# A change to a kernel

A Trainium2 kernel in Tile. Each change is traced through the code before it is run; then its result is given, and at the end why.

## The inputs

From the reference program:

~~~python
D_MODEL = 2048
BATCH = 1
SEQ = 256
DEPTH = 1
D_MIX = 2 * D_MODEL
D_ATTN = D_MODEL // 1
D_SSM = D_MIX - D_ATTN
N_HEADS = 16
HEAD_DIM = D_ATTN // N_HEADS
N_KV_HEADS = 4
Q_PER_KV = N_HEADS // N_KV_HEADS
KV_DIM = N_KV_HEADS * HEAD_DIM
CMP_LEN = 32
CMP_STRIDE = 16
CMP_HIDDEN = 256
SEL_BLOCK = 64
N_SEL = 16
WINDOW = 512
Q_BLOCK = 128
SSM_HEAD_DIM = 64
SSM_HEADS = D_SSM // SSM_HEAD_DIM
SSM_GROUPS = 4
SSM_STATE = 128
SSM_CONV = 4
SSM_CHUNK = 256
D_CONV_CH = D_SSM + 2 * SSM_GROUPS * SSM_STATE
D_FF = 5632
FFN_CONV = 3
IN_SIZES = (D_SSM, D_CONV_CH, SSM_HEADS, D_ATTN, KV_DIM, KV_DIM, KV_DIM, KV_DIM, KV_DIM, KV_DIM, 3 * N_HEADS)
D_IN = D_SSM + D_CONV_CH + SSM_HEADS + D_ATTN + 6 * KV_DIM + 3 * N_HEADS
NORM_EPS = 1e-6
NEG_INF = -1e30
FORCE_SCORE = 1e4
kernel_name = 'hymba_ssd_nsa_convffn_block'
_drawn_inputs = setup_inputs
def setup_inputs(seed: int = 0) -> dict:
    key = jax.random.key(seed)
    ks = jax.random.split(key, 24)
    nrm = lambda k, shape, s: jax.random.normal(k, shape, jnp.float32) * s
    gain = lambda k, shape: 1.0 + 0.02 * jax.random.normal(k, shape, jnp.float32)
    dt0 = jnp.exp(jax.random.uniform(ks[5], (DEPTH, SSM_HEADS), jnp.float32, np.log(1e-3), np.log(1e-1)))
    return {
        'x': nrm(ks[0], (BATCH, SEQ, D_MODEL), 1.0),
        'mix_norm_w': gain(ks[1], (DEPTH, D_MODEL)),
        'w_in': nrm(ks[2], (DEPTH, D_MODEL, D_IN), D_MODEL ** -0.5),
        'ssm_conv_w': nrm(ks[3], (DEPTH, SSM_CONV, D_CONV_CH), SSM_CONV ** -0.5),
        'ssm_conv_b': nrm(ks[4], (DEPTH, D_CONV_CH), 0.01),
        'ssm_dt_bias': dt0 + jnp.log(-jnp.expm1(-dt0)),
        'ssm_a_log': jnp.log(jax.random.uniform(ks[6], (DEPTH, SSM_HEADS), jnp.float32, 1.0, 16.0)),
        'ssm_d': 1.0 + 0.1 * jax.random.normal(ks[7], (DEPTH, SSM_HEADS), jnp.float32),
        'ssm_norm_w': gain(ks[8], (DEPTH, D_SSM)),
        'cmp_pos_k': nrm(ks[9], (DEPTH, CMP_LEN, HEAD_DIM), 0.1),
        'cmp_w1_k': nrm(ks[10], (DEPTH, CMP_LEN * HEAD_DIM, CMP_HIDDEN), (CMP_LEN * HEAD_DIM) ** -0.5),
        'cmp_w2_k': nrm(ks[11], (DEPTH, CMP_HIDDEN, HEAD_DIM), CMP_HIDDEN ** -0.5),
        'cmp_pos_v': nrm(ks[12], (DEPTH, CMP_LEN, HEAD_DIM), 0.1),
        'cmp_w1_v': nrm(ks[13], (DEPTH, CMP_LEN * HEAD_DIM, CMP_HIDDEN), (CMP_LEN * HEAD_DIM) ** -0.5),
        'cmp_w2_v': nrm(ks[14], (DEPTH, CMP_HIDDEN, HEAD_DIM), CMP_HIDDEN ** -0.5),
        'attn_norm_w': gain(ks[15], (DEPTH, D_ATTN)),
        'w_out': nrm(ks[16], (DEPTH, D_MIX, D_MODEL), D_MIX ** -0.5),
        'ffn_norm_w': gain(ks[17], (DEPTH, D_MODEL)),
        'w_up': nrm(ks[18], (DEPTH, D_MODEL, 2 * D_FF), D_MODEL ** -0.5),
        'ffn_conv_w': nrm(ks[19], (DEPTH, FFN_CONV, 2 * D_FF), FFN_CONV ** -0.5),
        'ffn_conv_b': nrm(ks[20], (DEPTH, 2 * D_FF), 0.01),
        'w_down': nrm(ks[21], (DEPTH, D_FF, D_MODEL), D_FF ** -0.5),
        'final_norm_w': gain(ks[22], (D_MODEL,)),
    }
def setup_inputs(seed=0):
    import zlib
    import numpy as np
    out = dict(_drawn_inputs(seed))
    spreads = {}
    factors = {'ssm_conv_b': 7.616,
     'ssm_norm_w': 5.418,
     'cmp_pos_k': 8.0,
     'attn_norm_w': 5.035,
     'ffn_norm_w': 4.984,
     'ffn_conv_b': 8.0,
     'final_norm_w': 2.827}
    for name, (base, spread) in spreads.items():
        noise = np.random.default_rng([zlib.crc32(name.encode()), seed]).standard_normal(out[name].shape)
        drawn = base * np.exp(spread * noise) if base else spread * noise
        out[name] = __import__('jax').numpy.asarray(drawn.astype(out[name].dtype))
    for name, factor in factors.items():
        out[name] = (out[name] * factor).astype(out[name].dtype)
    return out
~~~

## The kernel

This version passes the check below. Parts that the changes do not touch are left out, as marked.

~~~python
import math
from collections import deque
from contextlib import ExitStack
import concourse.bass as bass
import concourse.tile as tile
from concourse import mybir
from concourse.masks import make_identity
from concourse._compat import with_exitstack
F32 = mybir.dt.float32
F32R = mybir.dt.float32r
AF = mybir.ActivationFunctionType
ALU = mybir.AluOpType
AX = mybir.AxisListType
P = 128
D = 2048
L = 256
NT = 2
DFF = 5632
NK = D // P
NH = 16
NG = 4
NCMP = 15
NHID = 256
NSH = 32
EPS = 1e-6
AHEAD, LOADS, FIRST_LOADS, WARM = 3, 7, 3, 22
RAWS, SPLITS, LATE = 4, 4, 4
R_SSM = 1.5
RATE = {"b": 2, "c": 2, "dt": 2, "x": 2, "ck": 1, "cv": 1, "q": 1.45, "z": 1.45}
PLAN = "b0 b1 c0 c1 x0 dt x1 x2 x3 x4 x5 x6 x7 kc0 kc1 vc0 vc1 ks0+ks1|ck vs kw0+kw1|cv vw " \
       "q0 q1 q2 q3 z0 z1 q4 q5 z2 z3 q6 q7 z4 z5 z6 z7"
NEG = -1e30
SCALE = 128 ** -0.5
C_Z, C_XS, C_B, C_C, C_DT, C_Q = 0, 2048, 4096, 4608, 5120, 5152
C_KC, C_VC, C_KS, C_VS, C_KW, C_VW, C_GL = 7200, 7712, 8224, 8736, 9248, 9760, 10272
# ... lines 36 to 42 left out
):
    nc = tc.nc
    x, out = x[0], out[0]
    w_in, w_out, w_up, w_down = w_in[0], w_out[0], w_up[0], w_down[0]
    const = ctx.enter_context(tc.tile_pool(name="const", bufs=1))
    gp = ctx.enter_context(tc.tile_pool(name="gp", bufs=1))
    stage = ctx.enter_context(tc.tile_pool(name="stage", bufs=3))
    tmp = ctx.enter_context(tc.tile_pool(name="tmp", bufs=2))
    mmp = ctx.enter_context(tc.tile_pool(name="mmp", bufs=4, space=bass.MemoryType.PSUM))
    auxp = ctx.enter_context(tc.tile_pool(name="auxp", bufs=4, space=bass.MemoryType.PSUM))
    dram = ctx.enter_context(tc.tile_pool(name="dram", bufs=1, space=bass.MemoryType.DRAM))
    def big(slot, shape, dtype, name):
        return gp.tile(shape, dtype, tag=f"G{slot}", name=name)
    def wide(slot, shape, dtype, name):
        return gp.tile(shape, dtype, tag=f"H{slot}", name=name)
    def mm_bank():
        return mmp.tile([P, 512], F32, tag="mm", name="mm")
    def aux_bank():
        return auxp.tile([P, 512], F32, tag="aux", name="aux")
    def t256(tag, bufs=2):
        return tmp.tile([P, L], F32, tag=tag, name=tag, bufs=bufs)
    class Pinned:
        def __init__(self, eng):
            self.eng = eng
        def __getattr__(self, name):
            fn = getattr(self.eng, name)
            if not pin:
                return fn
            return lambda *a, **kw: tc.keep_in_program_order(fn(*a, **kw))
    pin = []
    V, A, T = Pinned(nc.vector), Pinned(nc.scalar), nc.tensor
    def split(hi, lo, src):
        A.activation(hi, src, AF.Copy)
        V.tensor_tensor(lo, src, hi.bitcast(F32), op=ALU.subtract)
    def split_scaled(hi, lo, src, col):
        A.activation(hi, src, AF.Copy, scale=col)
        V.scalar_tensor_tensor(lo, src, col, hi.bitcast(F32), op0=ALU.mult, op1=ALU.subtract)
    xin = []
    for t in range(NT):
        for hf in range(2):
# ... lines 83 to 87 left out
    ident = const.tile([P, P], F32, name="ident")
    make_identity(nc, ident)
    sqrt_set = const.tile([P, 1], F32, name="sqrt_set")
    V.memset(sqrt_set, 1.0)
    eps_t = const.tile([P, 1], F32, name="eps_t")
    V.memset(eps_t, EPS)
    tri = const.tile([P, P], F32, name="tri")
    nc.gpsimd.memset(tri, 1.0)
    nc.gpsimd.affine_select(tri, tri, pattern=[[1, P]], compare_op=ALU.is_ge, fill=0.0, base=0, channel_multiplier=-1)
    t31 = const.tile([P, 1], F32, name="t31")
# ... lines 98 to 100 left out
    for t in range(NT):
        ns = t + 1
        d_ = const.tile([P, 16 + 256 * ns], F32, name=f"dm{t}")
# ... lines 104 to 111 left out
    ones = const.tile([P, 1], F32, name="ones")
    nc.gpsimd.memset(ones, 1.0)
    def load_sqrt(src):
        A.activation(sqrt_set, src, AF.Sqrt)
    load_sqrt(sqrt_set)
    def rsqrt_parts(ssq, n, name, more=None):
        v = const.tile([P, n], F32, name=f"{name}_v")
        r = const.tile([P, n], F32, name=f"{name}_r")
        q = const.tile([P, n], F32, name=f"{name}_q")
        A.activation(r, ssq, AF.Sqrt, bias=eps_t if more is None else more, scale=1.0 / D)
        V.tensor_scalar(v, ssq, 1.0 / D, EPS if more is None else more, op0=ALU.mult, op1=ALU.add)
        V.reciprocal(r, r)
        if n == 1:
            V.scalar_tensor_tensor(q, r, v, r, op0=ALU.mult, op1=ALU.mult)
        else:
            V.tensor_tensor(q, r, r, op=ALU.mult)
            V.tensor_tensor(q, q, v, op=ALU.mult)
        V.tensor_scalar(q, q, -0.5, 1.5, op0=ALU.mult, op1=ALU.add)
        return r, q
    def rsqrt_mean(ssq, n, name):
        r, q = rsqrt_parts(ssq, n, name)
        V.tensor_tensor(r, r, q, op=ALU.mult)
        return r
    hc = [wide(i, [P, 4, 2, L], F32R, f"hcat{i}") for i in range(4)]
    hcat = lambda k: hc[k // 4][:, k % 4]
    mixc = const.tile([P, NK], F32, name="mixc")
    def norm_x():
        ps = aux_bank()
# ... lines 140 to 144 left out
        parts = []
        for t in range(NT):
            part = const.tile([P, 3], F32, name=f"xsq{t}")
# ... lines 148 to 155 left out
        for t in range(NT):
            tot = const.tile([P, 1], F32, name=f"xss{t}")
# ... lines 158 to 162 left out
    def split_x(ks):
        for k in ks:
            ps = aux_bank()
            c = (k % 8) * P
            for t in range(NT):
                T.transpose(ps[:, t * P:(t + 1) * P], xin[2 * t + k // 8][:, c:c + P], ident)
            split_scaled(hcat(k)[:, 0], hcat(k)[:, 1], ps[:, 0:256], mixc[:, k:k + 1])
    prm = const.tile([P, 584], F32, name="prm")
    O_CW, O_CB, O_SN, O_AN, O_FN, O_PK, O_PV, O_FW, O_FB = 0, 96, 120, 136, 152, 168, 200, 232, 496
    pcol = lambda i: prm[:, i:i + 1]
    dtb = const.tile([NSH, 1], F32, name="dtb")
    nA = const.tile([NSH, 1], F32, name="nA")
    drow = const.tile([P, NSH], F32, name="drow")
    dcol = const.tile([P, NK], F32, name="dcol")
# ... lines 177 to 179 left out
        def prow(srcs):
            pt = big(24 + len(prow_specs), [P, P], F32, f"prow{len(prow_specs)}")
            r = 0
            for s_ in srcs:
                nc.sync.dma_start(pt[r:r + s_.shape[0], :], s_)
                r += s_.shape[0]
            prow_specs.append((pt, r))
# ... lines 187 to 208 left out
    steps = []
    aux = deque()
    def tick(n):
        while n > 0 and aux:
            try:
                next(aux[0])
                n -= 1
            except StopIteration:
                aux.popleft()
    def drain():
        while aux:
            tick(1)
    def exhaust(gen):
        for _ in gen:
            pass
    def capture(fn, *a, **kw):
        k = len(steps)
        fn(*a, **kw)
        sub = steps[k:]
        del steps[k:]
        return sub
    def interleave(a, b):
        for s_, t_ in zip(a, b):
            steps.extend((s_, t_))
    class Step:
        pass
    def add_chunk(pieces, nk, ncol, mm, post=None, ticks=2, pre=None):
        kh = nk // 2
        for hf in range(2):
            s = Step()
            def load(hf=hf, s=s):
                raw = stage.tile([P, 1024], F32, tag="raw", name="raw", bufs=RAWS)
                s.raw = raw[:, :kh * ncol].rearrange("p (k c) -> p k c", k=kh)
                for dst, src in pieces(s.raw, hf * kh, kh):
                    nc.sync.dma_start(dst, src)
            def prep_hi(s=s):
                hi = stage.tile([P, 1024], F32R, tag="hi", name="whi", bufs=SPLITS)
                hv = hi[:, :kh * ncol].rearrange("p (k c) -> p k c", k=kh)
                A.activation(hv, s.raw, AF.Copy)
                s.w = [hv]
            def prep_lo(s=s):
                lo = stage.tile([P, 1024], F32R, tag="lo", name="wlo", bufs=SPLITS)
                lv = lo[:, :kh * ncol].rearrange("p (k c) -> p k c", k=kh)
                V.tensor_tensor(lv, s.raw, s.w[0].bitcast(F32), op=ALU.subtract)
                s.w.append(lv)
# ... lines 254 to 260 left out
            steps.append(s)
    def chan_pair(src, k_of, evac, nk=NK, ticks=2, pre=None):
        st = {}
        for kk in range(0, nk, 8):
            def mm(hf, w, kk=kk):
                hv, lv = w
                if kk == 0 and hf == 0:
                    st["ps"] = [mm_bank(), mm_bank()]
                ks = [(kl, kk + hf * 4 + kl) for kl in range(4)]
                for kl, k in ks:
                    for c in range(2):
                        T.matmul(st["ps"][c], hv[:, kl, c * P:(c + 1) * P], k_of(k), start=(k == 0), stop=False)
                for c in range(2):
                    for kl, k in ks:
                        T.matmul(st["ps"][c][:, 256:512], lv[:, kl, c * P:(c + 1) * P], k_of(k)[:, 0, :],
                                 start=False, stop=(k == nk - 1))
            def post():
                for c in range(2):
                    evac(c, st["ps"][c])
            add_chunk(lambda rv, k0, n, kk=kk: [(rv, src[(kk + k0) * P:(kk + k0 + n) * P, :].rearrange("(k p) c -> p k c", p=P))],
                      8, 256, mm, post if kk + 8 == nk else None, ticks, pre if kk == 0 else None)
    def join(ps, scale=None, out_=None):
        rt = t256("rt")
        u = t256("u") if out_ is None else out_
        if scale is None:
            A.activation(rt, ps[:, 256:512], AF.Copy)
            V.tensor_tensor(u, ps[:, 0:256], rt, op=ALU.add)
        else:
            A.activation(rt, ps[:, 256:512], AF.Copy, scale=scale)
            V.scalar_tensor_tensor(u, ps[:, 0:256], scale, rt, op0=ALU.mult, op1=ALU.add)
        return u
    def tok_group(src, nk, act, evac, ticks=2):
        st = {}
        for kk in range(0, nk, 4):
            def mm(hf, w, kk=kk, ts=range(NT)):
                hv, lv = w
                if kk == 0 and hf == 0:
                    st["ps"] = [mm_bank() for _ in range(NT)]
                ks = [(kl, kk + hf * 2 + kl) for kl in range(2)]
                for t in ts:
                    for kl, k in ks:
                        for hl in range(2):
                            T.matmul(st["ps"][t], act(k)[:, hl, t * P:(t + 1) * P], hv[:, kl],
                                     start=(k == 0 and hl == 0), stop=False)
                for t in ts:
                    for kl, k in ks:
                        T.matmul(st["ps"][t], act(k)[:, 0, t * P:(t + 1) * P], lv[:, kl],
                                 start=False, stop=(k == nk - 1))
            def post():
                for t in range(NT):
                    evac(t, st["ps"][t])
            add_chunk(lambda rv, k0, n, kk=kk: [(rv, src[(kk + k0) * P:(kk + k0 + n) * P, :].rearrange("(k p) c -> p k c", p=P))],
                      4, 512, mm, post if kk + 4 >= nk else None, ticks)
        return st
    tokp = const.tile([P, NT, 112], F32, name="tokp")
# ... lines 316 to 318 left out
    acum_d = dram.tile([NSH, L], F32, name="acum_d")
    def dt_softplus(t80):
        dw = big(31, [NSH, 4, L], F32, "dtw")
        xb, m, z2, p_ = (dw[:, i] for i in range(4))
# ... lines 323 to 326 left out
        V.tensor_scalar(m, xb, 0.0, None, op0=ALU.max)
        A.activation(e, xb, AF.Abs)
        yield
        A.activation(e, e, AF.Exp, scale=-1.0)
        A.activation(nA, nA, AF.Exp)
        V.tensor_scalar(nA, nA, -1.0, None, op0=ALU.mult)
        V.tensor_scalar(z2, e, 2.0, None, op0=ALU.add)
        V.reciprocal(z2, z2)
        V.tensor_tensor(e, e, z2, op=ALU.mult)
        V.tensor_tensor(z2, e, e, op=ALU.mult)
# ... lines 337 to 344 left out
        V.scalar_tensor_tensor(p_, p_, 1.0, e, op0=ALU.add, op1=ALU.mult)
        V.scalar_tensor_tensor(m, p_, 2.0, m, op0=ALU.mult, op1=ALU.add)
        V.tensor_scalar(xb, m, nA, None, op0=ALU.mult)
        V.tensor_tensor_scan(e, ones_r, xb, 0.0, op0=ALU.mult, op1=ALU.add)
        A.dma_start(acum_d, e)
        yield
        ps = aux_bank()
# ... lines 352 to 360 left out
        V.tensor_scalar(gates, gates, 1.0, None, op0=ALU.add)
# ... lines 362 to 364 left out
    dst = {}
    def dt_mm(hf, w):
        hv, lv = w
        if hf == 0:
            dst["ps"] = mm_bank()
        for kl in range(8):
            k = hf * 8 + kl
            T.matmul(dst["ps"][0:80], hv[:, kl], hcat(k), start=(k == 0), stop=False)
            T.matmul(dst["ps"][0:80, 256:512], lv[:, kl], hcat(k)[:, 0], start=False, stop=(k == NK - 1))
    def dt_post():
        ps = dst["ps"]
        rt, u = t256("rt"), big(33, [P, L], F32, "t80")
        A.activation(rt[0:80], ps[0:80, 256:512], AF.Copy)
        V.tensor_tensor(u[0:80], ps[0:80, 0:256], rt[0:80], op=ALU.add)
        aux.append(dt_softplus(u))
    def dt_job():
        add_chunk(lambda rv, k0, n: [(rv[:, :, 0:32], w_in[k0 * P:(k0 + n) * P, C_DT:C_DT + 32].rearrange("(k p) c -> p k c", p=P)),
                              (rv[:, :, 32:80], w_in[k0 * P:(k0 + n) * P, C_GL:C_GL + 48].rearrange("(k p) c -> p k c", p=P))],
                  16, 80, dt_mm, dt_post)
    def conv_ssm(ps, i):
        u = join(ps)
        acc = t256("acc")
        A.activation(acc, u, AF.Identity, bias=pcol(O_CB + i), scale=pcol(O_CW + 72 + i))
        for j in range(1, 4):
            V.scalar_tensor_tensor(acc[:, j:], u[:, :L - j], pcol(O_CW + (3 - j) * 24 + i), acc[:, j:],
                                   op0=ALU.mult, op1=ALU.add)
        return acc
# ... lines 392 to 396 left out
        for st in range(2):
# ... lines 398 to 408 left out
    def bc_evac(which, g0):
        def evac(c, ps):
            g = g0 + c
            acc = conv_ssm(ps, 16 + which * 4 + g)
            A.activation(acc, acc, AF.Silu)
            split(bc[g][:, which, 0], bc[g][:, which, 1], acc)
            if which == 1:
                aux.append(cb_group(g))
        return evac
    xs = []
    xdt = []
    def make_xdt(i):
        xd = big(16 + i, [P, NT, 512], F32, f"xdt{i}")
        xdt.append(xd)
        for t in range(NT):
            ps = aux_bank()
            for j in range(4):
                T.transpose(ps[:, j * P:(j + 1) * P], xs[i][:, j, t * P:(t + 1) * P], ident)
            V.tensor_tensor(xd[:, t].rearrange("p (h e) -> p h e", e=64), ps.rearrange("p (h e) -> p h e", e=64),
                            dt_tok(t)[:, 8 * i:8 * i + 8].unsqueeze(2).to_broadcast([P, 8, 64]), op=ALU.mult)
            yield
# ... lines 430 to 467 left out
    blk_gen, kv_done, cmp_done = [], [], []
    def xs_evac(pr):
        def evac(c, ps):
            i = pr * 2 + c
            acc = conv_ssm(ps, i)
            if i % 4 == 0:
                xs.append(big(8 + i // 4, [P, 4, L], F32, f"xs{i // 4}"))
            A.activation(xs[i // 4][:, i % 4], acc, AF.Silu)
            if i % 4 == 3:
                ssm_gens.append(make_xdt(i // 4))
                aux.append(ssm_gens[-1])
            if i == 15:
                ssm_gens.append(ssm_heads())
                aux.append(ssm_gens[-1])
# ... lines 482 to 486 left out
    def kc_evac(which, g0):
        def evac(c, ps):
            g = g0 + c
            if g == 0:
                kcv[which] = big(31 + which, [P, NG, L], F32, f"kcv{which}")
            join(ps, out_=kcv[which][:, g])
            if g == 3:
                kv_done.append(which)
                if which == 0 or 0 in cmp_done:
                    queue_blocks(which)
        return evac
    blk = [None] * 4
    def queue_blocks(which):
        blk_gen.append(blocks(which))
        aux.appendleft(blk_gen[which])
    def blocks(which):
        pos = O_PK if which == 0 else O_PV
        kv = kcv[which].rearrange("p g (m b) -> p b g m", b=16)
        for qd in range(4):
            bt = big(12 + qd, [P, 8, 2, 60], F32R, f"blk{which}{qd}")
            blk[qd] = bt
            bf = tmp.tile([P, 512], F32, tag="w512", name="blkf", bufs=1)[:, 0:480].rearrange("p (b r) -> p b r", b=8)
# ... lines 509 to 514 left out
    def kx_evac(b, g0):
        def evac(c, ps):
            g = g0 + c
            if kcat[g] is None:
                kt = big(20 + g, [P, 2, 528], F32R, f"kcat{g}")
                V.memset(kt[:, :, 15:16].bitcast(F32), 0.0)
                kcat[g] = kt
            u = join(ps).rearrange("p (s k) -> p s k", s=2)
            dv_ = [kcat[g][:, hl, 16:528].rearrange("p (s b k) -> p s b k", s=2, b=2)[:, :, b] for hl in range(2)]
            split(dv_[0], dv_[1], u)
        return evac
    def cmp_job(which, w1, ticks):
        st = {}
        w1v = w1[0].rearrange("(o d) c -> d o c", d=P)
        for qd in range(4):
            def mm(hf, w, qd=qd):
                hv, lv = w
                if qd == 0 and hf == 0:
                    st["ps"] = aux_bank()
                for i in range(4):
                    pos = qd * 8 + hf * 4 + i
                    b_ = blk[qd][:, hf * 4 + i]
                    if pos == 0:
                        T.matmul(st["ps"][0:120, 0:256], b_, hv[:, i], start=True, stop=False)
                    T.matmul(st["ps"][0:60, 0:256], b_[:, 0], lv[:, i], start=False, stop=False)
                    if pos > 0:
                        T.matmul(st["ps"][0:120, 0:256], b_, hv[:, i], start=False, stop=(pos == 31))
            def post():
                aux.appendleft(cmp_tail(which, st["ps"]))
                cmp_done.append(which)
                if which == 0 and 1 in kv_done:
                    queue_blocks(1)
            add_chunk(lambda rv, k0, n, qd=qd: [(rv, w1v[:, qd * 8 + k0:qd * 8 + k0 + n, :])], 8, 256, mm,
                      post if qd == 3 else None, ticks, (lambda: exhaust(blk_gen[which])) if qd == 0 else None)
    def thrice(v):
        return v.unsqueeze(2).to_broadcast([P, v.shape[1], 3, NCMP])
    def places(v):
        return v.rearrange("p a (i k) -> p a i k", i=3)[:, :, :, 0:NCMP]
    def cmp_tail(which, ps1):
        w2 = tmp.tile([P, 2, P], F32, tag="w2", name="w2", bufs=1)
# ... lines 555 to 558 left out
        ps = aux_bank()
# ... lines 560 to 562 left out
        rt = t256("rt")[:, 0:120].rearrange("p (j r) -> p j r", j=2)
# ... lines 564 to 577 left out
        ps = aux_bank()
# ... lines 579 to 597 left out
    def v_evac(b):
        def evac(t, ps):
            if b == 0 and t == 0:
                for g_ in ssm_gens:
                    exhaust(g_)
            vt = big(16 + 2 * b + t, [P, 2, 512], F32R, f"v{b}{t}")
            split(vt[:, 0], vt[:, 1], ps)
            vv[b, t] = vt
        return evac
# ... lines 607 to 610 left out
    def attention(g):
# ... lines 612 to 614 left out
        nm = [tmp.tile([P, 4, 3], F32, tag=f"nm{t}", name=f"nm{t}", bufs=1) for t in range(NT)]
        sm = [tmp.tile([P, 4, 3], F32, tag=f"sm{t}", name=f"sm{t}", bufs=1) for t in range(NT)]
        slope = [2.0 ** (-0.5 * (4 * g + h + 1)) for h in range(4)]
        def scores(t, h):
            qh = q[h // 2][:, h % 2, :, t * P:(t + 1) * P]
            dstp = p0[:, h] if t == 0 else p1[h // 2][:, h % 2]
            for lo_, n in ((0, 272), (272, 256))[:t + 1]:
                ps = aux_bank()
                kh, kl = kcat[g][:, 0, lo_:lo_ + n], kcat[g][:, 1, lo_:lo_ + n]
                T.matmul(ps[:, :n], qh[:, 0], kh, start=True, stop=False)
                T.matmul(ps[:, :n], qh[:, 0], kl, start=False, stop=False)
                T.matmul(ps[:, :n], qh[:, 1], kh, start=False, stop=True)
                V.scalar_tensor_tensor(dstp[:, lo_:lo_ + n], dm[t][:, lo_:lo_ + n], slope[h], ps[:, :n],
                                       op0=ALU.mult, op1=ALU.add)
        def stats(t, pt, hs):
            n = len(hs)
            o_ = nm[t][:, hs[0]:hs[0] + n]
            V.tensor_reduce(o_[:, :, 0], pt[:, :, 0:16], axis=AX.X, op=ALU.max, negate=True)
            if t == 0:
                V.tensor_reduce(o_[:, :, 1:3], pt[:, :, 16:272].rearrange("p h (b k) -> p h b k", b=2),
                                axis=AX.X, op=ALU.max, negate=True)
            else:
                for i in range(n):
                    V.tensor_reduce(o_[:, i, 1:3], pt[:, i, 16:528].rearrange("p (s b k) -> p b s k", s=2, b=2),
                                    axis=AX.XY, op=ALU.max, negate=True)
        def exps(t, h):
            pt = p0[:, h] if t == 0 else p1[h // 2][:, h % 2]
            for b in range(3):
                if b == 0:
                    v_ = pt[:, 0:16]
                elif t == 0:
                    v_ = pt[:, 16 + (b - 1) * P:16 + b * P]
                else:
                    v_ = pt[:, 16:528].rearrange("p (s b k) -> p s b k", s=2, b=2)[:, :, b - 1]
                A.activation(v_, v_, AF.Exp, bias=nm[t][:, h, b:b + 1], accum_out=sm[t][:, h, b:b + 1])
# ... lines 650 to 665 left out
        def place_cmp(t):
            pc[t] = tmp.tile([P, 512], F32, tag="w512", name="pc", bufs=1)[:, 0:384].rearrange("p (h k) -> p h k", h=4)
            V.memset(pc[t], 0.0)
            for h0, src in ((0, p0),) if t == 0 else ((0, p1[0]), (2, p1[1])):
                n = src.shape[1]
                V.tensor_tensor(places(pc[t][:, h0:h0 + n]), thrice(src[:, :, 0:NCMP]),
                                sm[t][:, h0:h0 + n, 0:1].unsqueeze(3).to_broadcast([P, n, 3, NCMP]), op=ALU.mult)
        def trans(t, blk_):
            lo_ = 16 + (blk_ - 1) * P
            ps = aux_bank()
            for h in range(4):
                pt = p0[:, h] if t == 0 else p1[h // 2][:, h % 2]
# ... lines 678 to 683 left out
            if blk_ == 0:
                A.activation(r[0:96, 0], ps[0:96], AF.Copy)
                V.tensor_tensor(r[32:64, 0], ps[32:64], r[32:64, 0].bitcast(F32), op=ALU.subtract)
            else:
                split(r[:, 0], r[:, 1], ps)
            return r
        def pv(po, t, blk_, r, first, last):
            gs = slice(g * P, (g + 1) * P)
            if blk_ == 0:
                T.matmul(po, vcmp[0][0:96, gs], r[0:96, 0], start=first, stop=last)
                return
            vt = vv[(blk_ - 1) % 2, (blk_ - 1) // 2]
            vh, vl = vt[:, 0, gs], vt[:, 1, gs]
            T.matmul(po, vh, r[:, 0], start=first, stop=False)
            T.matmul(po, vl, r[:, 0], start=False, stop=False)
            T.matmul(po, vh, r[:, 1], start=False, stop=last)
        def finish(po, t):
            pov = po.rearrange("p (h q) -> p h q", h=4)
            A.activation(yat[g][:, :, t * P:(t + 1) * P], pov, AF.Copy)
            sq = tmp.tile([P, 512], F32, tag="w512", name="asqt", bufs=1)
            A.activation(sq, po, AF.Square)
            acc = asq[0][:, t * P:(t + 1) * P]
            sv = sq.rearrange("p (h q) -> p q h", h=4)
            if g == 0:
                V.tensor_reduce(acc, sv, axis=AX.X, op=ALU.add)
            else:
                rd = t256("acc")[:, 0:P]
                V.tensor_reduce(rd, sv, axis=AX.X, op=ALU.add)
                V.tensor_tensor(acc, acc, rd, op=ALU.add)
        for h in range(4):
            scores(0, h)
            yield
        stats(0, p0, range(4))
        for h in range(4):
            scores(1, h)
            exps(0, h)
            if h == 3:
                scored.add(g)
            yield
        norm(0, p0, range(4))
# ... lines 724 to 740 left out
        yield
        po = aux_bank()
        a0 = trans(0, 0)
        norm(1, p1[1], [2, 3])
        pv(po, 0, 1, a1, True, False)
        yield
        pv(po, 0, 2, a2, False, False)
        prev = trans(1, 1)
        yield
        pv(po, 0, 0, a0, False, True)
        finish(po, 0)
        place_cmp(1)
        po = aux_bank()
        for b in (2, 3, 4, 0):
            nxt = trans(1, b)
            pv(po, 1, b - 1 if b else 4, prev, b == 2, False)
            prev = nxt
            yield
        pv(po, 1, 0, prev, False, True)
        finish(po, 1)
        yield
    def q_evac(pr):
        def evac(c, ps):
            if c == 0:
                if pr >= 3:
                    while (pr - 3) // 2 not in scored:
                        tick(1)
                qp[pr] = big(24 + pr % 3, [P, 2, 2, L], F32R, "qp")
            u = join(ps, scale=SCALE)
            split(qp[pr][:, c, 0], qp[pr][:, c, 1], u)
            if pr % 2 == 1 and c == 1:
                aux.append(attention(pr // 2))
        return evac
    ssq = [None]
    def z_evac(pr):
        def evac(c, ps):
            i = pr * 2 + c
            u = join(ps)
            s_ = t256("acc")
            A.activation(s_, u, AF.Silu)
            y = xs[i // 4][:, i % 4]
            V.tensor_tensor(y, y, s_, op=ALU.mult)
            if i == 0:
                ssq[0] = t256("bc1", 1)
                A.activation(ssq[0], y, AF.Square)
            else:
                A.activation(s_, y, AF.Square)
                V.tensor_tensor(ssq[0], ssq[0], s_, op=ALU.add)
        return evac
    pair_of = {
        "b": (C_B, lambda pr: bc_evac(0, 2 * pr)), "c": (C_C, lambda pr: bc_evac(1, 2 * pr)), "x": (C_XS, xs_evac),
        "kc": (C_KC, lambda pr: kc_evac(0, 2 * pr)), "vc": (C_VC, lambda pr: kc_evac(1, 2 * pr)),
        "ks": (C_KS, lambda pr: kx_evac(0, 2 * pr)), "kw": (C_KW, lambda pr: kx_evac(1, 2 * pr)),
        "q": (C_Q, q_evac), "z": (C_Z, z_evac),
    }
    def job(word):
# ... lines 797 to 799 left out
        elif word in ("vs", "vw"):
            b = 0 if word == "vs" else 1
            c0 = (C_VS, C_VW)[b]
            tok_group(w_in[:, c0:c0 + 512], NK, hcat, v_evac(b), ticks=rate)
        elif word in ("ck", "cv"):
            cmp_job(0 if word == "ck" else 1, cmp_w1_k if word == "ck" else cmp_w1_v, rate)
        else:
            c0, evac = pair_of[word[:-1]]
            pr = int(word[-1])
            chan_pair(w_in[:, c0 + pr * 256:c0 + (pr + 1) * 256], hcat, evac(pr), ticks=rate)
    for group in PLAN.split():
        sides = [[capture(job, w) for w in side.split("+")] for side in group.split("|")]
        sides = [[s_ for sub in side for s_ in sub] for side in sides]
        n_ = max(len(side) for side in sides)
        order = sorted((((k + 0.5) * n_ / len(side), si, k) for si, side in enumerate(sides) for k in range(len(side))))
        steps.extend(sides[si][k] for _, si, k in order)
    ys = [None] * 16
    ycat = lambda k: ys[k // 2][:, k % 2]
    rr = {}
    def token_rsqrt(sq, name):
        ps = aux_bank()
        for t in range(NT):
            T.matmul(ps[:, t:t + 1], sq(t), ones[:, 0:1], start=True, stop=True)
        return rsqrt_mean(ps[:, 0:2], 2, name)
    def split_attn():
        rr["a"] = token_rsqrt(lambda t: asq[0][:, t * P:(t + 1) * P], "ra")
        yield
        for k in range(16):
            if k % 2 == 0:
                ys[k // 2] = big(16 + k // 2, [P, 2, 2, L], F32R, f"ya{k}")
            split_scaled(ycat(k)[:, 0], ycat(k)[:, 1], yat[k // 4][:, k % 4], pcol(O_AN + k))
            if k % 2 == 1:
                yield
    def split_ssm():
        for k in range(16):
            if k % 2 == 0:
                ys[8 + k // 2] = big(24 + k // 2, [P, 2, 2, L], F32R, f"ys{k}")
            split_scaled(ycat(16 + k)[:, 0], ycat(16 + k)[:, 1], xs[k // 4][:, k % 4], pcol(O_SN + k))
            if k % 2 == 1:
                yield
        rr["s"] = token_rsqrt(lambda t: ssq[0][:, t * P:(t + 1) * P], "rs")
        yield
    x1 = [None] * 4
    xsq = const.tile([P, NT, 4], F32, name="xsqs")
    hc2 = [None] * 4
    hcat2 = lambda k: hc2[k // 4][:, k % 4]
    def transpose_x1(c):
        for kk in range(4):
            k = 4 * c + kk
            if kk == 0:
                hc2[c] = wide(c, [P, 4, 2, L], F32R, f"hcatf{c}")
            ps = aux_bank()
            for t in range(NT):
                T.transpose(ps[:, t * P:(t + 1) * P], x1[c][:, t, kk * P:(kk + 1) * P], ident)
            split_scaled(hcat2(k)[:, 0], hcat2(k)[:, 1], ps[:, 0:256], pcol(O_FN + k))
            yield
    def wout_evac(c, part):
        def evac(t, ps):
            sl = x1[c][:, t]
            V.scalar_tensor_tensor(sl, ps, rr[part][:, t:t + 1], sl, op0=ALU.mult, op1=ALU.add)
            if part == "s":
                jk = tmp.tile([P, 512], F32, tag="w512", name="junk", bufs=1)
                A.activation(jk, sl, AF.Square, accum_out=xsq[:, t, c:c + 1])
                if t == 1:
                    aux.append(transpose_x1(c))
                    if c == 3:
                        drain()
                        aux.append(make_r2())
        return evac
    r2bc = [None]
    def make_r2():
        tot = const.tile([P, NT], F32, name="x1ss")
        V.tensor_reduce(tot, xsq, axis=AX.X, op=ALU.add)
        r2 = rsqrt_mean(tot, NT, "r2")
        yield
        ps = aux_bank()
        for t in range(NT):
            T.matmul(ps[:, t * P:(t + 1) * P], r2[:, t:t + 1].to_broadcast([P, P]), ident, start=True, stop=True)
        r2bc[0] = t256("bc1", 1)
        V.tensor_copy(r2bc[0], ps[:, 0:256])
        yield
    n_before = len(steps)
    for c in range(4):
        for part, r0_ in (("a", 0), ("s", D)):
            tok_group(w_out[r0_:r0_ + D, c * 512:(c + 1) * 512], NK,
                      (lambda k: ycat(k)) if part == "a" else (lambda k: ycat(16 + k)), wout_evac(c, part))
    def start_wout():
        drain()
        aux.append(split_attn())
        drain()
        aux.append(split_ssm())
    steps[n_before].pre = start_wout
    def load_x(c):
        def f():
            x1[c] = big(12 + c, [P, NT, 512], F32, f"x1_{c}")
            for t in range(NT):
                nc.sync.dma_start(x1[c][:, t], x[t * P:(t + 1) * P, c * 512:(c + 1) * 512])
        return f
    for c in range(4):
        steps[n_before + 16 * c + 1].pre = load_x(c)
    steps[n_before + 7].drain_after = True
    acts = [None] * 22
    act_slots = [8, 9, 10, 11] + list(range(16, 34))
    acat = lambda k: acts[k // 2][:, k % 2]
    gl_ = {}
    def conv_ffn(ps, i, out_):
        u = join(ps)
        V.tensor_tensor(u, u, r2bc[0], op=ALU.mult)
        A.activation(out_, u, AF.Identity, bias=pcol(O_FB + i), scale=pcol(O_FW + 176 + i))
        for j in range(1, 3):
            V.scalar_tensor_tensor(out_[:, j:], u[:, :L - j], pcol(O_FW + (2 - j) * 88 + i), out_[:, j:],
                                   op0=ALU.mult, op1=ALU.add)
    def gate_evac(pr):
        def evac(c, ps):
            if c == 0:
                drain()
            g_ = t256("gate", 2)
            conv_ffn(ps, pr * 2 + c, g_)
            A.activation(g_, g_, AF.Silu)
            gl_[c] = g_
        return evac
    def val_evac(pr):
        def evac(c, ps):
            k = pr * 2 + c
            acc = t256("acc")
            conv_ffn(ps, 44 + k, acc)
            V.tensor_tensor(acc, acc, gl_[c], op=ALU.mult)
            if c == 0:
                acts[pr] = big(act_slots[pr], [P, 2, 2, L], F32R, f"act{pr}")
            split(acat(k)[:, 0], acat(k)[:, 1], acc)
        return evac
    for pr in range(22):
        chan_pair(w_up[:, pr * 256:(pr + 1) * 256], hcat2, gate_evac(pr))
        chan_pair(w_up[:, DFF + pr * 256:DFF + (pr + 1) * 256], hcat2, val_evac(pr))
    fsq = const.tile([P, NT, 4], F32, name="fsq")
    fnw = []
    xw = []
    def load_fnw():
        ft = wide(0, [P, 4, 512], F32, "fnw")
        nc.sync.dma_start(ft.rearrange("p c e -> p (c e)"), final_norm_w.partition_broadcast(P))
        fnw.append(ft)
        for hf in range(2):
            xw.append(wide(1 + hf, [P, 2, NT, 512], F32, f"xw{hf}"))
    def down_evac(c):
        def evac(t, ps):
            sl = x1[c][:, t]
            V.tensor_tensor(sl, ps, sl, op=ALU.add)
            jk = tmp.tile([P, 512], F32, tag="w512", name="junk", bufs=1)
            A.activation(jk, sl, AF.Square, accum_out=fsq[:, t, c:c + 1])
            V.tensor_tensor(xw[c // 2][:, c % 2, t], sl, fnw[0][:, c], op=ALU.mult)
        return evac
    fpart = const.tile([P, NT], F32, name="fpart")
    def partial_sums():
        V.tensor_reduce(fpart, fsq[:, :, 0:3], axis=AX.X, op=ALU.add)
        V.tensor_scalar(fpart, fpart, 1.0 / D, EPS, op0=ALU.mult, op1=ALU.add)
    def finish_tokens(t):
        rf, qf = rsqrt_parts(fsq[:, t, 3:4], 1, f"rf{t}", more=fpart[:, t:t + 1])
        for hf in range(2):
            o_ = xw[hf][:, :, t]
            for c in range(2):
                V.tensor_scalar(o_[:, c], o_[:, c], rf, qf, op0=ALU.mult, op1=ALU.mult)
            nc.sync.dma_start(out[t * P:(t + 1) * P, hf * 1024:(hf + 1) * 1024].rearrange("p (c e) -> p c e", c=2), o_)
    n_down = len(steps)
    for c in range(4):
        dst_ = tok_group(w_down[:, c * 512:(c + 1) * 512], 44, acat, down_evac(c))
    steps[n_down + 2].pre = load_fnw
    steps[n_down + 40].pre = lambda: load_sqrt(fsq[:, 0, 0:1])
    steps[-12].pre = partial_sums
    last = steps[-LATE:]
    for s_ in last[:-1]:
        s_.mm = lambda s_=s_: s_.mm_t(0)
    def last_mm():
        last[-1].mm_t(0)
        down_evac(3)(0, dst_["ps"][0])
        finish_tokens(0)
        for s_ in last:
            s_.mm_t(1)
        down_evac(3)(1, dst_["ps"][1])
        finish_tokens(1)
    last[-1].mm = last_mm
    last[-1].post = None
    n = len(steps)
    li = pi = 0
    def loads_to(i):
        nonlocal li
        while li < n and li <= i:
            if steps[li].load:
                steps[li].load()
            li += 1
    loads_to(FIRST_LOADS)
    load_params()
    norm_x()
    pin.append(1)
    steps[0].prep[0]()
    split_x(range(0, 4))
    steps[0].prep[1]()
    steps[1].prep[0]()
    split_x(range(4, 8))
    steps[1].prep[1]()
    pi = 2
    credit = 0.0
    for i in range(n):
        loads_to(i + LOADS)
        while pi < n and pi <= i + (AHEAD if i > 1 else 2):
            for f_ in steps[pi].prep:
                f_()
            pi += 1
        s = steps[i]
        if s.pre:
            s.pre()
        s.mm()
        if i < 2:
            split_x(range(8 + 4 * i, 12 + 4 * i))
        elif i == 3:
            pin.clear()
            make_params()
        if s.post:
            s.post()
        credit = min(credit + s.ticks, 4.0)
        tick(int(credit))
        credit -= int(credit)
        if getattr(s, "drain_after", False):
            drain()
_INS = ['x', 'mix_norm_w', 'w_in', 'ssm_conv_w', 'ssm_conv_b', 'ssm_dt_bias', 'ssm_a_log', 'ssm_d', 'ssm_norm_w',
        'cmp_pos_k', 'cmp_w1_k', 'cmp_w2_k', 'cmp_pos_v', 'cmp_w1_v', 'cmp_w2_v', 'attn_norm_w', 'w_out',
        'ffn_norm_w', 'w_up', 'ffn_conv_w', 'ffn_conv_b', 'w_down', 'final_norm_w']
_OUTS = [((1, 256, 2048), 'float32')]
def kernel(**inputs):
    import numpy as _np
    import concourse.bacc as _bacc
    import concourse.tile as _tile
    from concourse import mybir as _mybir
    from concourse.bass_utils import run_bass_kernel_spmd as _run
    nc = _bacc.Bacc("TRN2", target_bir_lowering=False, num_devices=1)
    arrays, args = {}, []
    for name in _INS:
        a = _np.ascontiguousarray(inputs[name])
        arrays[f"in_{name}_dram"] = a
        args.append(nc.dram_tensor(f"in_{name}_dram", a.shape, _mybir.dt.from_np(a.dtype), kind="ExternalInput").ap())
    for i, (shape, dtype) in enumerate(_OUTS):
        dt = _mybir.dt.from_np(_np.dtype(dtype))
        args.append(nc.dram_tensor(f"out_{i}_dram", shape, dt, kind="ExternalOutput").ap())
    with _tile.TileContext(nc) as tc:
        hymba_kernel(tc, *args)
    r = _run(nc, [arrays], core_ids=[0])
    got = tuple(r.results[0][f"out_{i}_dram"] for i in range(len(_OUTS)))
    return got[0]
~~~

## The check

Each version is built for the chip and then run in the instruction-level simulator with its race detector on. The run must end, and the outputs must be finite and agree with the reference within bounds. A version can fail by a data race, a semaphore race, a deadlock, NaN or inf, wrong values, a read of memory that it has not written, or a refusal by the build. The simulator fills memory that was never written with NaN and refuses most reads of bytes that still belong to an earlier tile. Tile gives a tile its slot at its first write; tiles of one tag take their slots in the order in which the code first writes them, while other ready work may be reordered; a deadlock over slots is found when the kernel is built. The race detector takes semaphore waits and drains, with what follows from them, as order. Queue order serves between TensorE's matmuls and transposes, except in the row-tile case below; on another engine it does not order a compute instruction's write after an earlier compute instruction's read, whatever the distance. It also counts as data races, when nothing orders them, two engines on one PSUM bank and 32-partition quadrant, reads included; two matmuls from different row tiles of one tiling mode into one bank and quadrant; and two Pool instructions in which different Q7 cores both read or both write the same 16 partitions, the cores being counted from each operand's start partition. A wait on an engine's compute instruction covers its earlier compute instructions. Most reads of SBUF or PSUM bytes last written under another tensor's name are refused, padding included.

## Change 1, to the kernel above

~~~diff
--- before.py
+++ after.py
@@ -933,51 +933,229 @@
         chan_pair(w_up[:, DFF + pr * 256:DFF + (pr + 1) * 256], hcat2, val_evac(pr))
     fsq = const.tile([P, NT, 4], F32, name="fsq")
     fnw = []
-    xw = []
+    tqs = []
     def load_fnw():
         ft = wide(0, [P, 4, 512], F32, "fnw")
         nc.sync.dma_start(ft.rearrange("p c e -> p (c e)"), final_norm_w.partition_broadcast(P))
         fnw.append(ft)
-        for hf in range(2):
-            xw.append(wide(1 + hf, [P, 2, NT, 512], F32, f"xw{hf}"))
+    def prod_steps(src, np_, pr, act, banks, first, last):
+        for kl in range(2):
+            k = 2 * pr + kl
+            def mm(hf, w, k=k, kl=kl, ids=((0, 0), (0, 1), (1, 0), (1, 1))):
+                hv, lv = w
+                x_ = banks["x"]
+                if not x_:
+                    x_.extend(banks["xb"]() for _ in range(4))
+                for t, n in ids:
+                    for hl in range(2):
+                        T.matmul(x_[2 * t + n], act(k)[:, hl, t * P:(t + 1) * P], hv[:, n],
+                                 start=(first and kl == 0 and hl == 0), stop=False)
+                for t, n in ids:
+                    T.matmul(x_[2 * t + n], act(k)[:, 0, t * P:(t + 1) * P], lv[:, n],
+                             start=False, stop=(last and kl == 1))
+            s = Step()
+            def load(k=k, s=s):
+                raw = stage.tile([P, 1024], F32, tag="raw", name="raw", bufs=RAWS)
+                s.raw = raw.rearrange("p (n c) -> p n c", n=2)
+                nc.sync.dma_start(raw, src[k * P:(k + 1) * P, np_ * 1024:(np_ + 1) * 1024])
+            s.load = load
+            s.prep = halves(s, lambda s=s: s.raw)
+            s.mm = lambda s=s, mm=mm: mm(0, s.w)
+            s.mm_ids = lambda ids, s=s, mm=mm: mm(0, s.w, ids=ids)
+            s.post = s.pre = None
+            s.ticks = 2
+            steps.append(s)
+    def halves(s, src, n=2):
+        def prep_hi():
+            hi = stage.tile([P, 1024], F32R, tag="hi", name="whi", bufs=SPLITS)
+            hv = hi.rearrange("p (n c) -> p n c", n=2)
+            A.activation(hv[:, 0:n], src()[:, 0:n], AF.Copy)
+            s.w = [hv]
+        def prep_lo():
+            lo = stage.tile([P, 1024], F32R, tag="lo", name="wlo", bufs=SPLITS)
+            lv = lo.rearrange("p (n c) -> p n c", n=2)
+            V.tensor_tensor(lv[:, 0:n], src()[:, 0:n], s.w[0].bitcast(F32)[:, 0:n], op=ALU.subtract)
+            s.w.append(lv)
+        return prep_hi, prep_lo
+    def seven_steps(src, np_, pr, parts, banks, first, last):
+        st = {}
+        def product(bank, a_, w, n, x_first=False):
+            (hv, lv), (ah, al) = w, a_()
+            kw = dict(start=False, stop=False)
+            T.matmul(bank, ah, hv[:, n], start=x_first, stop=False)
+            T.matmul(bank, al, hv[:, n], **kw)
+            T.matmul(bank, ah, lv[:, n], start=False, stop=last and any(bank is b for b in banks["y"]))
+        def y(i):
+            if not banks["y"]:
+                banks["y"].extend(banks["yb"]() for _ in range(4))
+            return banks["y"][i]
+        def mm_a(s):
+            product(y(0), lambda: parts["a11"], s.w, 0, first)
+            product(y(1), lambda: parts["s1"], s.w, 1, first)
+        def mm_b(s):
+            product(banks["x"][0], lambda: parts["a12"], s.w, 0)
+            product(banks["x"][1], lambda: parts["s4"], s.w, 1)
+        def mm_c(s):
+            product(y(2), lambda: parts["s2"], s.w, 0, first)
+            product(y(3), lambda: parts["s3"], s.w, 1, first)
+        def mm_d(s):
+            product(banks["x"][2], lambda: parts["a22"], s.w, 0)
+        def load_row(kl):
+            def load():
+                raw = stage.tile([P, 1024], F32, tag="raw", name="raw", bufs=RAWS)
+                st[kl] = raw.rearrange("p (n c) -> p n c", n=2)
+                k = 2 * pr + kl
+                nc.sync.dma_start(raw, src[k * P:(k + 1) * P, np_ * 1024:(np_ + 1) * 1024])
+            return load
+        def t1():
+            V.tensor_tensor(st[0][:, 1], st[0][:, 1], st[0][:, 0], op=ALU.subtract)
+        def t23():
+            q_ = tqs[0][:, 0]
+            st["q"] = q_
+            V.tensor_tensor(q_[:, 0], st[1][:, 1], st[0][:, 1], op=ALU.subtract)
+            V.tensor_tensor(q_[:, 1], q_[:, 0], st[0][:, 0], op=ALU.subtract)
+        def t4():
+            q_ = tqs[0][:, 1]
+            st["r"] = q_
+            V.tensor_tensor(q_[:, 0], st[1][:, 0], st["q"][:, 0], op=ALU.subtract)
+        def ready():
+            while "a22" not in parts:
+                tick(1)
+        for mm, load, pre, key, n in ((mm_a, load_row(0), t1, 0, 2), (mm_b, load_row(1), None, 1, 2),
+                                      (mm_c, None, t23, "q", 2), (mm_d, None, t4, "r", 1)):
+            s = Step()
+            s.load = load
+            hl = halves(s, lambda key=key: st[key], n)
+            s.prep = ((pre,) if pre else ()) + hl
+            s.mm = lambda s=s, mm=mm: mm(s)
+            s.post = None
+            s.pre = ready if key == 0 else None
+            s.ticks = 0
+            steps.append(s)
+    def sums(pr, places_, parts):
+        at = acts[pr]
+        a_ = tmp.tile([P, 512], F32, tag="w512", name="arow", bufs=1).rearrange("p (k t) -> p k t", k=2)
+        V.tensor_tensor(a_, at[:, :, 0].bitcast(F32), at[:, :, 1].bitcast(F32), op=ALU.add)
+        a11, a21, a12, a22 = a_[:, 0, 0:P], a_[:, 0, P:], a_[:, 1, 0:P], a_[:, 1, P:]
+        sv = tqs[0][:, 1, 1].rearrange("p (s t) -> p s t", s=4)
+        yield
+        V.tensor_tensor(sv[:, 0], a21, a22, op=ALU.add)
+        V.tensor_tensor(sv[:, 1], sv[:, 0], a11, op=ALU.subtract)
+        V.tensor_tensor(sv[:, 2], a11, a21, op=ALU.subtract)
+        V.tensor_tensor(sv[:, 3], a12, sv[:, 1], op=ALU.subtract)
+        yield
+        spots = places_() + [at[:, 0, :, P:]]
+        for i in range(4):
+            split(spots[i][:, 0], spots[i][:, 1], sv[:, i])
+            parts[f"s{i + 1}"] = spots[i][:, 0], spots[i][:, 1]
+            if i % 2:
+                yield
+        parts["a11"] = at[:, 0, 0, 0:P], at[:, 0, 1, 0:P]
+        parts["a12"] = at[:, 1, 0, 0:P], at[:, 1, 1, 0:P]
+        parts["a22"] = at[:, 1, 0, P:], at[:, 1, 1, P:]
+    SEVEN = list(range(8))
+    spare = []
+    def make_spare():
+        for i in (2, 3):
+            h_ = wide(i, [P, 8, 2, P], F32R, f"sums{i}")
+            spare.extend(h_[:, j] for j in range(8))
+        for tag in ("rt", "u", "acc", "gate"):
+            for _ in range(2):
+                spare.append(tmp.tile([P, 2, P], F32R, tag=tag, name=f"sums_{tag}", bufs=2))
+    parts = [{} for _ in SEVEN]
+    def gather():
+        make_spare()
+        for i, pr in enumerate(SEVEN):
+            yield from sums(pr, lambda i=i: spare[3 * i:3 * i + 3], parts[i])
+    def start_down():
+        drain()
+        tq = wide(1, [P, 2, 2, 512], F32, "tq")
+        tqs.append(tq)
+        aux.append(gather())
+    def merge(np_, banks):
+        y_ = banks["y"]
+        c0, c1 = x1[2 * np_], x1[2 * np_ + 1]
+        u, v = tqs[0][:, 0, 0], tqs[0][:, 0, 1]
+        add = lambda o, a, b: V.tensor_tensor(o, a, b, op=ALU.add)
+        A.activation(u, y_[2], AF.Copy)
+        add(c0[:, 0], y_[0], c0[:, 0])
+        add(u, y_[0], u)
+        yield
+        add(v, y_[1], u)
+        add(c1[:, 0], c1[:, 0], v)
+        yield
+        add(u, y_[3], u)
+        add(c0[:, 1], c0[:, 1], u)
+        yield
+        add(u, y_[1], u)
+        add(c1[:, 1], c1[:, 1], u)
+        yield
     def down_evac(c):
         def evac(t, ps):
             sl = x1[c][:, t]
             V.tensor_tensor(sl, ps, sl, op=ALU.add)
             jk = tmp.tile([P, 512], F32, tag="w512", name="junk", bufs=1)
             A.activation(jk, sl, AF.Square, accum_out=fsq[:, t, c:c + 1])
-            V.tensor_tensor(xw[c // 2][:, c % 2, t], sl, fnw[0][:, c], op=ALU.mult)
+            V.tensor_tensor(sl, sl, fnw[0][:, c], op=ALU.mult)
         return evac
     fpart = const.tile([P, NT], F32, name="fpart")
-    def partial_sums():
-        V.tensor_reduce(fpart, fsq[:, :, 0:3], axis=AX.X, op=ALU.add)
-        V.tensor_scalar(fpart, fpart, 1.0 / D, EPS, op0=ALU.mult, op1=ALU.add)
+    def partial_sums(t):
+        V.tensor_reduce(fpart[:, t:t + 1], fsq[:, t, 0:3], axis=AX.X, op=ALU.add)
+        V.tensor_scalar(fpart[:, t:t + 1], fpart[:, t:t + 1], 1.0 / D, EPS, op0=ALU.mult, op1=ALU.add)
     def finish_tokens(t):
         rf, qf = rsqrt_parts(fsq[:, t, 3:4], 1, f"rf{t}", more=fpart[:, t:t + 1])
-        for hf in range(2):
-            o_ = xw[hf][:, :, t]
-            for c in range(2):
-                V.tensor_scalar(o_[:, c], o_[:, c], rf, qf, op0=ALU.mult, op1=ALU.mult)
-            nc.sync.dma_start(out[t * P:(t + 1) * P, hf * 1024:(hf + 1) * 1024].rearrange("p (c e) -> p c e", c=2), o_)
+        for c in range(4):
+            o_ = x1[c][:, t]
+            V.tensor_scalar(o_, o_, rf, qf, op0=ALU.mult, op1=ALU.mult)
+            (nc.scalar if c % 2 else nc.sync).dma_start(out[t * P:(t + 1) * P, c * 512:(c + 1) * 512], o_)
+    plain = [pr for pr in range(22) if pr not in SEVEN]
+    orders = ["pppp" + "sp" * 8 + "pp", "pp" + "sp" * 4 + "p" + "sp" * 4 + "ppp"]
+    down = []
     n_down = len(steps)
-    for c in range(4):
-        dst_ = tok_group(w_down[:, c * 512:(c + 1) * 512], 44, acat, down_evac(c))
+    for np_, order in enumerate(orders):
+        banks = {"x": [], "y": [], "xb": aux_bank if np_ == 0 else mm_bank, "yb": mm_bank if np_ == 0 else aux_bank}
+        down.append(banks)
+        left = {"p": list(plain), "s": list(range(len(SEVEN)))}
+        for i, o in enumerate(order):
+            j = left[o].pop(0)
+            if o == "p":
+                prod_steps(w_down, np_, j, acat, banks, i == 0, i == len(order) - 1)
+            else:
+                seven_steps(w_down, np_, SEVEN[j], parts[j], banks, j == 0, j == len(SEVEN) - 1)
+                if j == len(SEVEN) - 1:
+                    steps[-1].post = lambda np_=np_, banks=banks: aux.append(merge(np_, banks))
+        if np_ == 0:
+            def post0(banks=banks):
+                drain()
+                for t in range(NT):
+                    for n_ in range(2):
+                        down_evac(n_)(t, banks["x"][2 * t + n_])
+            steps[-1].post = post0
+    steps[n_down].pre = start_down
     steps[n_down + 2].pre = load_fnw
-    steps[n_down + 40].pre = lambda: load_sqrt(fsq[:, 0, 0:1])
-    steps[-12].pre = partial_sums
+    steps[n_down + 64].pre = lambda: load_sqrt(fsq[:, 0, 0:1])
     last = steps[-LATE:]
-    for s_ in last[:-1]:
-        s_.mm = lambda s_=s_: s_.mm_t(0)
+    for i, s_ in enumerate(last[:-1]):
+        s_.mm = (lambda s_=s_: s_.mm_ids(((0, 0), (0, 1)))) if i < 2 else (lambda s_=s_: s_.mm_ids(((0, 0),)))
     def last_mm():
-        last[-1].mm_t(0)
-        down_evac(3)(0, dst_["ps"][0])
+        drain()
+        x_ = down[1]["x"]
+        last[-1].mm_ids(((0, 0),))
+        down_evac(2)(0, x_[0])
+        partial_sums(0)
+        for s_ in last[-2:]:
+            s_.mm_ids(((0, 1),))
+        down_evac(3)(0, x_[1])
         finish_tokens(0)
         for s_ in last:
-            s_.mm_t(1)
-        down_evac(3)(1, dst_["ps"][1])
+            s_.mm_ids(((1, 0),))
+        down_evac(2)(1, x_[2])
+        partial_sums(1)
+        for s_ in last:
+            s_.mm_ids(((1, 1),))
+        down_evac(3)(1, x_[3])
         finish_tokens(1)
     last[-1].mm = last_mm
-    last[-1].post = None
     n = len(steps)
     li = pi = 0
     def loads_to(i):
~~~

### Trace

1. Hunks in order.
- `xw = []` becomes `tqs = []`, and `load_fnw` drops the `xw` tiles on tags H1 and H2.
- `prod_steps`: four PSUM banks, raw loads of [128,1024], and tags raw, hi and lo.
- `halves`: hi/lo preparation for n = 1 or 2.
- `seven_steps`: four steps per k pair with two raw loads, in-place `t1`, and the `tqs` q and r regions.
- `sums`, `make_spare`, `gather`: tag w512 (`arow`), H2, H3, two tiles each of rt, u, acc and gate, and part of `acts[pr]`.
- `start_down` (H1 tile `tq`) and `merge` (y banks into `x1`).
- `down_evac` and `finish_tokens` now work in place in `x1`, with stores from sync and scalar; `partial_sums(t)` now handles one t at a time.
- Two passes over column halves, new `pre`/`post` hooks, and a new `last_mm`.

2. Is the seven-product algebra right? With B11 = `st[0][:,0]`, B12 = `st[0][:,1]`, B21 = `st[1][:,0]`, B22 = `st[1][:,1]`:
- `t1` gives T1 = B12-B11 in place. `t23` gives q0 = B22-T1 and q1 = q0-B11 = B22-B12. `t4` gives r0 = B21-q0.
- The sums are s1 = a21+a22, s2 = s1-a11, s3 = a11-a21, s4 = a12-s2.
- Banks: y0 = a11·B11, y1 = s1·T1, y2 = s2·q0, y3 = s3·q1. x0 takes a12·B21, x1 takes s4·B22, x2 takes a22·r0.
- `merge` adds y0 to C11; y0+y2+y1 to C12; y0+y2+y3 to C21; y0+y2+y3+y1 to C22.
- C21 expands to s2·q0 + a11·B11 + s3·q1 + a22·(B21-q0), which reduces to a21·B11 + a22·B21. The signs agree, since r0 is the negated T4 and is added.

3. Counts. `orders[0]` has 4+8+2 = 14 p and 8 s; `orders[1]` has 2+4+1+4+3 = 14 p and 8 s. `plain` holds 22-8 = 14 pairs, so every pop is met. A pass is 14·2+8·4 = 60 steps.

4. Do the hooks collide? Step n_down+64 is the fifth of pass 1, after "pp", so it is `mm_a` of the first s pair, and its `ready` is overwritten by `load_sqrt`. `ready` matters only while `"a22" not in parts`; pass 0 has filled every dict by its own `ready` on each key 0 step. `load_sqrt` reads `fsq[:,0,0:1]`, written by `post0` after step 59. Steps n_down and n_down+2 are p steps with `s.pre = None` before.

5. Can `tick(1)` in `ready` spin on an empty queue? `start_down` appends `gather()` at n_down, and the first s step is n_down+8. `gather` sets `"a22"` at the end of each `sums`, so the loop ends with it still queued or just done.

6. Accumulation flags. x banks: the first p has start for kl 0, hl 0, in each of four ids, each its own full bank. Seven-step writes into x use `start=False`, and come after at least two p pairs. y banks: `mm_a` and `mm_c` of j = 0 pass `first` into `x_first`, once per bank. The Trainium skill's PSUM page has `first_mm` clear the whole bank's bits over the quadrants written; no bank holds two groups here, so nothing is lost.

7. PSUM capacity and slot order. Pass 0: x = 4 aux, y = 4 mm; pass 1 swaps. First writes run x 0,1,2,3 by the ids order and y 0,1,2,3 by `mm_a` then `mm_c`, matching creation. Pass 1's x takes the mm slots of pass 0's y, whose readers in `merge` are all emitted by `drain()` in `post0`. Pass 1's y, at step 64, takes aux slots read by `down_evac` in the same `post0`. `gather` takes no PSUM. No cycle shows.

8. Does overwriting `at[:, 0, :, P:]` destroy an operand? That is a21 hi and lo. Its only reader is the `arow` addition at the head of `sums`; the seven products use a11, a12, a22 and s1..s4. Pairs 0..7 are absent from `plain`, and pass 1 reuses the same parts. The overwrite is harmless.

9. Spare tiles: 2·8 + 4·2 = 24, and `spare[3*i:3*i+3]` for i = 7 ends at 24. H2/H3 are 8·2·128·4 = 8192 bytes, equal to `hcatf`'s 4·2·256·4. The tmp ones are 1024 bytes, as in `t256`. First writes follow the list order. Later code takes no rt, u, acc or gate tile, because down evacuation has no `join`; so holding both buffers blocks nobody. `tq` is 2·2·512·4 = 8192 bytes on H1, whose former holder is last read by the up matmuls.

10. Is `tq` shared wrongly? sv is `[:,1,1]`, r is `[:,1,0]`, q is `[:,0]`. `merge` uses q as u and v. Pass 0's merge is finished by step 59's `post0`; pass 1's first `t23` belongs to step 66, prepared at i = 63. Pass 1's merge follows the last `mm_c`, and no later `t23` exists. Within a pass `t23` overwrites q after the previous pair's halves were emitted; Tile tracks those reads. `tqs[0]` exists by then: the earliest `t23`, step 10, is prepared at step 7.

11. Raw slots, 4. Row 0 lives from its load to `t23`, row 1 to `t4`. Sequence a, b, p, p, a': a' needs only a's release, which needs c's preparation, and that depends on older work. hi/lo: each step takes a slot of an older step, whose matmuls may need `gather` parts; `gather` uses neither raw nor hi/lo. No circle closes.

12. Unwritten bytes? For `mm_d`, n = 1: hi and lo columns 0 only are written, and only `hv[:, 0]`, `lv[:, 0]` are read. `q_[:, 0]` of r is written whole. `arow` is written whole before a21 is cut, and no other w512 tile is made until `post0`.

13. Operand legality. Matmul takes [128,128] and [128,512] F32R into a 512-word bank. Every Vector instruction in `merge` has at most one PSUM input, and u is filled first by `A.activation`. ScalarE reads y2 while VectorE reads y0: different banks. Stores are SBUF [128,512] to DRAM from sync and scalar.

14. The tail. The last four steps are p steps. (0,0): steps 0, 1, 2 through `s_.mm`, then the last. (0,1): 0 and 1, then `last[-2:]`. (1,0) and (1,1): all four in `last_mm`. Each id is covered four times, and the last step carries stop. Four hi and four lo tiles stay live, equal to SPLITS. `drain()` completes `merge` before `down_evac(2)`. `partial_sums(t)` sees c = 0, 1 from `post0` and c = 2 just before; `finish_tokens` follows c = 3.

15. In-place `sl`: the square reads it on ScalarE before VectorE multiplies by `fnw`, a tracked write after read. fnw arrives at n_down+2, long before step 59.

16. Precision: sums are rebuilt from hi+lo in fp32 and split again, and only lo·lo is dropped, so the extra error is a small factor on fp32-like products. The bounds are not printed, which leaves a little doubt.

17. Forecast: no fault was met. The riskiest access is the overwrite of a21 by s4, closed by `plain = [pr for pr in range(22) if pr not in SEVEN]` and by the parts list omitting a21. The version is expected to pass.

Verdict before the run: it passes the check (chance of passing: 86 in 100).

### Result

The version passed the check.

## Why change 1 passed

A near version read memory that it had not written, or went out of bounds:

~~~text
RuntimeError: Attempt to read data for sbuf tensor fsq_138 (id: 35) accessed memory that's uninitialized
~~~

From that version to this one:

~~~diff
--- before.py
+++ after.py
@@ -1134,5 +1134,5 @@
     steps[n_down].pre = start_down
     steps[n_down + 2].pre = load_fnw
-    steps[n_down + 40].pre = lambda: load_sqrt(fsq[:, 0, 0:1])
+    steps[n_down + 64].pre = lambda: load_sqrt(fsq[:, 0, 0:1])
     last = steps[-LATE:]
     for i, s_ in enumerate(last[:-1]):
~~~

The easiest place to break was the hook that warms the Sqrt table. `load_sqrt(fsq[:, 0, 0:1])` reads a statistic, so it must come after the accumulating `A.activation(jk, sl, AF.Square, accum_out=fsq[:, t, c:c + 1])` for t = 0, c = 0. In the changed order that write occurs only in `post0`, on the last of pass 0's 14·2 + 8·4 = 60 steps, n_down+59. `steps[n_down + 64].pre` runs five steps later. It also replaces that step's `ready`, harmlessly: pass 0 has already filled every `parts` dict.

The near version kept n_down+40. There pass 0 is still running (8 + 5·6 = 38, so step 40 is the sixth s pair's `mm_c`) and nothing has written `fsq`. The message names exactly that tensor as uninitialized.

In the kernel before the change, 40 was safe: each `tok_group` made 22 steps, so column 0 was evacuated at n_down+21. The rule comes from the check and the message: no read of unwritten bytes. On a chip the near version would likely only put a stale root into `sqrt_set`, which no printed line uses afterwards; not run.

The algebra, the a21 overwrite and the `tq` sharing hold as printed.

The trace in hindsight. The forecast was right. Step 4 decided it: it placed n_down+64 as the first `mm_a` of pass 1, set `fsq[:,0,0:1]` as written by `post0` after step 59, and saw that the lost `ready` is not needed there. Recounted: 28 + 32 = 60 steps, pass 1 begins at 60, two p pairs take 60 to 63. The 24 entries of `spare`, the 8192-byte tags, `t23` at step 66 prepared at i = 63, and the tail's four ids over four steps also recount. Step 17 named the a21 overwrite as riskiest; the near run points to the hook of step 4 instead. Step 16's doubt over unprinted bounds is settled for the check by the pass.

To carry over. When a change reorders a stepped schedule, recompute each hook placed by a fixed step offset, such as `steps[n_down + 40].pre`, against the step that now first writes what the hook reads, and check which existing `pre` it replaces.
